# A change to a kernel

A Trainium2 kernel in Tile. Each change is traced through the code before it is run; then its result is given, and at the end why.

## The inputs

From the reference program:

~~~python
D_MODEL = 1024
BATCH = 1
SEQ = 512
DEPTH = 2
HEAD_DIM = 64
N_MIXERS = 4
GROUP_WIDTH = D_MODEL // N_MIXERS
RMS_EPS = 1e-6
ROPE_THETA = 500000.0
ROPE_DIM = HEAD_DIM // 4
NSA_HEADS = GROUP_WIDTH // HEAD_DIM
NSA_KV_DIM = HEAD_DIM
CMP_BLOCK = 32
CMP_STRIDE = 16
SEL_BLOCK = 64
SEL_TOP_N = 16
WINDOW = 512
SEL_Q_BLOCK = 64
WIN_Q_BLOCK = 128
FORCE_SCORE = 1e4
NSA_PROJ = GROUP_WIDTH + 6 * NSA_KV_DIM + 3 * NSA_HEADS
POOL_WINDOWS = (2, 4, 8, 16)
POOL_GROUP = GROUP_WIDTH // len(POOL_WINDOWS)
RWKV_HEADS = GROUP_WIDTH // HEAD_DIM
DECAY_LORA = 64
AAA_LORA = 64
MV_LORA = 32
GATE_LORA = 160
RWKV_GN_EPS = 64e-5
RWKV_PROJ = 3 * GROUP_WIDTH + DECAY_LORA + AAA_LORA + GATE_LORA
DIL_HEADS = GROUP_WIDTH // HEAD_DIM
DIL_PATTERNS = ((128, 1), (512, 4), (2048, 16))
DIL_Q_BLOCK = 128
DIL_PROJ = 3 * GROUP_WIDTH
IN_WIDTH = NSA_PROJ + GROUP_WIDTH + RWKV_PROJ + DIL_PROJ
N_EXPERTS = 16
N_EXPERT_GROUPS = 4
EXPERTS_PER_GROUP = N_EXPERTS // N_EXPERT_GROUPS
~~~

The reference program's inputs, by name, type and shape:

~~~text
x: float32 [1, 512, 1024]
c: float32 [1, 1024]
positions: int32 [1, 512]
ada_w: float32 [2, 1024, 6144]
ada_b: float32 [2, 6144]
norm_mix_g: float32 [2, 1024]
norm_ffn_g: float32 [2, 1024]
w_in: float32 [2, 1024, 2732]
w_out: float32 [2, 1024, 1024]
nsa_q_norm: float32 [2, 64]
nsa_k_norm: float32 [2, 3, 64]
nsa_cmp_pe: float32 [2, 2, 32, 64]
nsa_cmp_w1: float32 [2, 2, 2048, 64]
nsa_cmp_w2: float32 [2, 2, 64, 64]
pool_w: float32 [2, 4, 64, 64]
pool_scale: float32 [2, 256]
rwkv_mu: float32 [2, 1056]
rwkv_w0: float32 [2, 256]
rwkv_w2: float32 [2, 64, 256]
rwkv_a0: float32 [2, 256]
rwkv_a2: float32 [2, 64, 256]
rwkv_g2: float32 [2, 160, 256]
rwkv_k_k: float32 [2, 256]
rwkv_k_a: float32 [2, 256]
rwkv_r_k: float32 [2, 4, 64]
rwkv_ln_w: float32 [2, 256]
rwkv_ln_b: float32 [2, 256]
rwkv_v0: float32 [1, 256]
rwkv_v1: float32 [1, 256, 32]
rwkv_v2: float32 [1, 32, 256]
dil_q_norm: float32 [2, 64]
dil_k_norm: float32 [2, 64]
router_w: float32 [1024, 16]
router_b: float32 [16]
moe_w_gate: float32 [2, 16, 1024, 256]
moe_w_up: float32 [2, 16, 1024, 256]
moe_w_down: float32 [2, 16, 256, 1024]
~~~

## The kernel

This version passes the check below. Parts that the changes do not touch are left out, as marked.

~~~python
import math
from contextlib import ExitStack
from types import SimpleNamespace
import numpy as np
import concourse.bass as bass
import concourse.tile as tile
from concourse import mybir
from concourse._compat import with_exitstack
F32 = mybir.dt.float32
F32R = mybir.dt.float32r
BF = mybir.dt.bfloat16
I32 = mybir.dt.int32
U32 = mybir.dt.uint32
AF = mybir.ActivationFunctionType
OP = mybir.AluOpType
AX = mybir.AxisListType
PSUM = bass.MemoryType.PSUM
DRAM = bass.MemoryType.DRAM
L, D, S = 2, 1024, 512
NT = S // 128
NE, DE = 16, 256
NEG = -1e30
NG, NH = 39, 8
EPS = 1e-6
GN_EPS = 64e-5
EH = math.exp(-0.5)
BIG = 1e9
PROJ, ATT, WOUT, MOE = (900, 800), (300, 400), (600, 1600), (600, 1800)
HAM = 1
CSH = 600
CMAX = 3
ADP = 0
ADG = ("c0","hdone","hdone")
ADL = 0
ADE = "PPPPPPPP"
HWQ = 2
NQ = "VVAV"
SL = -1500
PP = 1
LD = (6,8,8,10,12,16,20,22,28)
PS = 1
KP = 2
XW = 0
XWQ = 2
FLY = 6
OV = 16
PRM = 6
NMX = 14
ET = 1
AT = 2
DN = 2
EU = 3
DEF = 0
AH = 3
PL = 0
NPA = 4
ORD = ("c2","t0","t1","t2")
QF = (1,0,0)
LOADS = (4,18,16,22)
Q_A, KC, VC, KS, VS, KW, VW, GL, UP, ZR = 0, 256, 320, 384, 448, 512, 576, 640, 652, 908
Z_R, Z_K, Z_V, Z_W, Z_A, Z_G = ZR, ZR + 256, ZR + 512, ZR + 768, ZR + 832, ZR + 896
Q_D = ZR + 1056
K_D, V_D = Q_D + 256, Q_D + 512
def _r(a, n):
    return list(range(a, a + n))
CHUNKS = {
# ... lines 67 to 113 left out
_CT = _const_tables()
CGROUPS = {
# ... lines 116 to 120 left out
_CO, _CN = {}, {}
# ... lines 122 to 127 left out
PCOLS = [("gmix", 8), ("mu", 9), ("w0", 2), ("a0", 2), ("kk", 2), ("ka", 2), ("rk", 2), ("lnw", 2),
         ("lnb", 2), ("v0", 2), ("psc", 2), ("gffn", 8)]
_PO = {}
# ... lines 131 to 134 left out
NPC = _o
def pack(inp):
# ... lines 137 to 149 left out
    a["w_out"] = np.ascontiguousarray(
        f["w_out"].reshape(L, 4, 2, 128, 2, 512).transpose(0, 4, 1, 3, 2, 5))
    gu = np.concatenate([f["moe_w_gate"], f["moe_w_up"]], -1).reshape(L, NE, 4, 2, 128, 512)
    a["w_gu"] = np.ascontiguousarray(gu.transpose(0, 1, 2, 4, 3, 5))
    dn = f["moe_w_down"].reshape(L, NE, 2, 128, 2, 512)
    a["w_dn"] = np.ascontiguousarray(dn.transpose(0, 1, 4, 3, 2, 5))
    def col(v, n):
        return v.reshape(L, n, 128).transpose(0, 2, 1)
# ... lines 158 to 179 left out
    rw = np.zeros((D, 32), np.float32)
    rw[:, :NE] = f["router_w"]
    a["rw"] = np.ascontiguousarray(rw.reshape(8, 128, 32).transpose(1, 0, 2))
    a["rb"] = np.ascontiguousarray(f["router_b"].reshape(1, NE))
    return a
def bc(ap, shape):
    return ap.to_broadcast(shape)
class _Clock:
    SEM = 130.0
    def __init__(self, nc):
        self.free = {}
        self.acc = {}
        self.pools = {}
        self.psum = set()
        self.form, self.lock = None, {"DVE": 0.0, "Pool": 0.0}
        self.dma = self.mark = 0.0
        self.off = False
        self.tick, self.cols, self.cold = 0.0, 0.0, True
        self.batch, self.batch_end = set(), 0.0
        nc.push_inst_callback(self.see)
    def alloc(self, tag, bufs, tile_):
        live = self.pools.setdefault(tag, [])
        base = 0.0
        if len(live) == bufs:
            n = min(live, key=self.last)
            base = self.last(n)
            live.remove(n)
            self.acc.pop(n, None)
        live.append(tile_.name)
        if tag in "ab":
            self.psum.add(tile_.name)
        self.acc[tile_.name] = [(0, 128, 0, 1 << 30, base, True, None)]
    def last(self, name):
        return max((a[4] for a in self.acc.get(name, ())), default=0.0)
    @staticmethod
    def region(ap):
        b = ap.bass_ap
        dims = [(int(x), int(y)) for x, y in b.ap]
        if len(dims) < 2:
            return b.tensor.name, 0, 128, 0, 1 << 30
        if dims[0][0] == 0 or "Tile" not in type(b.tensor).__name__:
            return b.tensor.name, 0, 128, 0, 1 << 30
        p0, lo = divmod(int(b.offset), dims[0][0])
        hi = lo + sum((n - 1) * st for st, n in dims[1:]) + 1
        return b.tensor.name, p0, p0 + dims[0][1], lo, hi
# ... lines 225 to 246 left out
    TICK, WARM = 10240 / 3, 3060.0
    def pass_time(self, t, cols=0.0):
        while t >= self.tick + self.TICK:
            self.cold = self.cols < self.WARM
            self.cols = 0.0
            self.tick += self.TICK
        self.cols += cols
# ... lines 254 to 331 left out
    def pe(self):
        return self.free.get("PE", 0.0)
class _Flag:
    done, ready = False, 0.0
class _Side(_Flag):
    def __init__(self, gen):
        self.gen, self.ready, self.wait, self.lead = gen, 0.0, None, None
class _Weaver:
    def __init__(self, clock):
        self.clock, self.sides = clock, []
        self.share, self.lead = PROJ
        self.streak = 0
    def spawn(self, gen, front=False, ready=0.0, lead=None):
        s = _Side(gen)
        s.lead = lead
        s.ready = max(self.clock.pe, ready)
        self.sides.insert(0 if front else len(self.sides), s)
        return s
    def _step(self, s):
        self.clock.mark = s.ready
        try:
            s.wait = next(s.gen)
        except StopIteration:
            s.done = True
            self.sides.remove(s)
        s.ready = self.clock.mark
    def _able(self):
        r = []
        for s in self.sides:
            if s.wait is not None and s.wait.done:
                s.ready, s.wait = max(s.ready, s.wait.ready), None
            if s.wait is None:
                r.append(s)
        return r
    def pace(self, p):
        self.share, self.lead = p
    def _run_ready(self, until=None):
        while until is None or self.clock.pe < until:
            for s in self._able():
                if s.ready + (self.lead if s.lead is None else s.lead) <= self.clock.pe:
                    self._step(s)
                    break
            else:
                return
    def _first(self):
        able = self._able()
        assert able, "streams wait for each other"
        self._step(min(able, key=lambda s: s.ready))
    def run(self, main):
        for r in main:
            self._run_ready(self.clock.pe + (CSH if self.clock.cold and self.streak < CMAX else self.share))
            self.streak = self.streak + 1 if self.clock.cold else 0
            while r is not None and not r.done:
                self._first()
                self._run_ready()
        while self.sides:
            self._first()
@with_exitstack
def fused(ctx: ExitStack, tc: tile.TileContext, A, out, dbg=None):
    nc = tc.nc
    V, SC, PE, GP, SY = nc.vector, nc.scalar, nc.tensor, nc.gpsimd, nc.sync
    ep = ctx.enter_context
    cst = ep(tc.tile_pool(name="cst", bufs=1))
    lay = ep(tc.tile_pool(name="lay", bufs=1))
    smp = ep(tc.tile_pool(name="smp", bufs=11))
    tip = ep(tc.tile_pool(name="tip", bufs=25))
    gp = ep(tc.tile_pool(name="gp", bufs=NG))
    hp = ep(tc.tile_pool(name="hp", bufs=NH))
    pa = ep(tc.tile_pool(name="pa", bufs=NPA, space=PSUM))
    pb = ep(tc.tile_pool(name="pb", bufs=8 - NPA, space=PSUM))
    dr = ep(tc.tile_pool(name="dr", bufs=1, space=DRAM))
    ep(tc.manual_schedule())
    K = _Clock(nc)
    W = _Weaver(K)
    def G(name, shape=(1024,), dt=F32):
        t_ = gp.tile([128] + list(shape), dt, name=name, tag="g")
        K.alloc("g", NG, t_)
        return t_
    def HG(name, shape=(512,), dt=F32):
        t_ = hp.tile([128] + list(shape), dt, name=name, tag="h")
        K.alloc("h", NH, t_)
        return t_
    def SM(name, w=128, dt=F32):
        return smp.tile([128, w], dt, name=name, tag="sm")
    def TI(name, w=64, dt=F32):
        return tip.tile([128, w], dt, name=name, tag="ti")
    def PA(name):
        t_ = pa.tile([128, 512], F32, name=name, tag="a")
        K.alloc("a", NPA, t_)
        return t_
    def PB(name):
        t_ = pb.tile([128, 512], F32, name=name, tag="b")
        K.alloc("b", 8 - NPA, t_)
        return t_
    def dump(name, ap):
        if dbg and name in dbg:
            GP.dma_start(dbg[name], ap)
    def row(src, off, n, parts=128):
        return bass.AP(tensor=src.tensor, offset=src.offset + off, ap=[[0, parts], [1, n]])
    def cgroup(name, tile_=None):
        n = _CN[name]
        t_ = tile_ if tile_ is not None else G("c_" + name)
        GP.dma_start(t_[:, :n], A["const_" + name])
        def get(k):
            g, o, w = _CO[k]
            assert g == name
            return t_[:, o:o + w]
        return get
    C = cgroup("base", cst.tile([128, _CN["base"]], F32, name="cbase"))
    ident = C("ident")
    one1 = cst.tile([128, 1], F32, name="one1")
    V.memset(one1, 1.0)
    oneb = cst.tile([128, 128], BF, name="oneb")
    V.memset(oneb, 1.0)
    xs_d = dr.tile([S, D], F32, name="xs_d")
    dtw = cst.tile([128, 4, 16, 3], BF, name="dtw")
    dti = cst.tile([128, 2, 4, 2], BF, name="dti")
    ioff = cst.tile([128, 2], F32, name="ioff")
    def load_x(src, q=None):
        r = []
        for t in range(NT):
            x_ = G("x")
            (q or SY).dma_start(x_, src[t * 128:(t + 1) * 128])
            r.append(x_)
        return r
    def rsqrt(x_, out_, n):
        xh, t_ = TI("rq_xh", n), TI("rq_t", n)
        V.tensor_scalar(xh, x_, -0.5, None, op0=OP.mult)
        V.tensor_scalar(out_.bitcast(I32), x_.bitcast(I32), 1, 0x7fffffff,
                        op0=OP.logical_shift_right, op1=OP.bitwise_xor)
        V.tensor_scalar(out_, out_, 1.835e-20, None, op0=OP.mult)
        for _ in range(3):
            V.tensor_tensor(t_, out_, out_, op=OP.mult)
            V.tensor_tensor(t_, t_, xh, op=OP.mult)
            V.scalar_tensor_tensor(out_, t_, 1.5, out_, op0=OP.add, op1=OP.mult)
# ... lines 467 to 475 left out
        for _ in range(3):
# ... lines 477 to 482 left out
    def split(src, h_, l_, eng=V):
        SC.activation(h_, src, AF.Copy)
        eng.tensor_tensor(l_, src, h_.bitcast(F32), op=OP.subtract)
    class Stream:
        def __init__(self, units, depth, ahead=1, raw=False, pool=0):
            self.u, self.depth, self.ahead, self.raw, self.cap = units, depth, ahead, raw, len(units)
            self.pool = pool
            self.nl = self.ns = self.i = 0
            self.loaded, self.ready = {}, {}
        def load(self, upto, q=SY):
            while self.nl < min(upto, self.cap):
                src, w = self.u[self.nl]
                v = G("raw")[:, :2 * w].rearrange("p (a b) -> p a b", a=2)
                q.dma_start(v, src)
                self.loaded[self.nl] = v
                self.nl += 1
        def presplit(self, upto, later=None):
            while self.ns < min(upto, self.cap):
                self.load(self.ns + 1)
                v, w = self.loaded.pop(self.ns), self.u[self.ns][1]
                h_ = G("wh", dt=F32R)[:, :2 * w].rearrange("p (a b) -> p a b", a=2)
                l_ = G("wl", dt=F32R)[:, :2 * w].rearrange("p (a b) -> p a b", a=2)
                eng = GP if self.pool and self.ns % self.pool == 0 else V
                if later is None:
                    split(v, h_, l_, eng)
                else:
                    SC.activation(h_, v, AF.Copy)
                    later.append((eng, l_, v, h_))
                self.ready[self.ns] = (h_, l_)
                self.ns += 1
        def get(self, later=None):
            i = self.i
            self.i += 1
            self.load(i + 1)
            if self.raw:
                self.load(i + 1 + self.depth)
                return self.loaded.pop(i)
            self.presplit(i + 1 + self.ahead, later)
            self.load(i + 1 + self.depth)
            return self.ready.pop(i)
    def mm3(o, sh, sl, mh, ml, first, last):
        PE.matmul(o, lhsT=sh, rhs=mh, start=first, stop=False)
        PE.matmul(o, lhsT=sh, rhs=ml, start=False, stop=False)
        PE.matmul(o, lhsT=sl, rhs=mh, start=False, stop=last)
    CORD = ["c0", "c1"] + list(ORD)
    def mix_units(l):
        u = [(A["win_" + n][l, k], len(CHUNKS[n])) for n in CORD for k in range(4)]
        return u + [(A["w_out"][l, j, k], 512) for j in range(2) for k in range(4)]
    def moe_units(l):
        u = []
        gu = lambda e, k: (A["w_gu"][l, e, k], 512)
        dn = lambda e, k: (A["w_dn"][l, e, k], 512)
        u += [gu(0, k) for k in range(4)]
        for e in range(NE):
            if e + 1 < NE:
                u += [gu(e + 1, k) for k in range(DN)]
            u += [dn(e, 0), dn(e, 1)]
            if e + 1 < NE:
                u += [gu(e + 1, k) for k in range(DN, 4)]
        return u
    cc_ = cst.tile([128, 8], F32, name="cc_")
    GP.dma_start(cc_, A["c"])
    zc = cst.tile([128, 8, 63], F32, name="zc")
    V.memset(zc, 0.0)
    th = TI("th", 8)
    SC.activation(th, cc_, AF.Tanh, scale=0.5)
    V.tensor_scalar(th, th, 0.5, 0.5, op0=OP.mult, op1=OP.add)
    V.tensor_tensor(zc[:, :, 31], th, cc_, op=OP.mult)
    MT = cst.tile([128, 512], F32, name="mt")
    MF = {(l, v): _Flag() for l in range(L) for v in range(6)}
    def mod_rows(l):
        GP.memset(MT, 0.0)
        GP.dma_start(MT[0:12], A["ada_b"][l])
        if l + 1 < L:
            GP.dma_start(MT[12:16], A["ada_b"][l + 1, 0:4])
# ... lines 558 to 592 left out
    on1 = cst.tile([128, 63], F32, name="on1")
    V.memset(on1, 0.0)
    V.memset(on1[:, 31:32], 1.0)
    def ada_pool(l, vs, *wait):
# ... lines 597 to 632 left out
        yield
    def brow(j):
        p_ = PB("brow")
        PE.matmul(p_, lhsT=bc(C("sel")[:, j:j + 1], [128, 128]), rhs=MT, start=True, stop=True)
        return p_
    def mcol(p_, j0, n):
        v_ = p_[:, 0:4 * n].rearrange("p (q j) -> p q j", q=4)
        for q in range(4):
            PE.matmul(v_[:, q], lhsT=MT[:, q * 128:(q + 1) * 128], rhs=C("sel")[:, j0:j0 + n], start=True, stop=True)
        return v_
    def qj(ap):
        return ap.rearrange("p (j q) -> p q j", j=2)
    rcs = cst.tile([128, 5, 16], F32, name="rcs")
    rsn = cst.tile([128, 5, 16], F32, name="rsn")
# ... lines 647 to 688 left out
    vfirst = cst.tile([128, 2, 512], F32, name="vfirst")
    def rope(v3, g, tt, np_=128):
        t1, t2 = SM("rp1"), SM("rp2")
        a1 = t1[:np_, :g * 16].rearrange("p (g c) -> p g c", g=g)
        a2 = t2[:np_, :g * 16].rearrange("p (g c) -> p g c", g=g)
        V.tensor_tensor(a1, v3[:, :, 0:16], bc(rcs[:np_, tt, None, :], [np_, g, 16]), op=OP.mult)
        V.tensor_tensor(a2[:, :, 0:8], v3[:, :, 8:16], bc(rsn[:np_, tt, None, 0:8], [np_, g, 8]), op=OP.mult)
        V.tensor_tensor(a2[:, :, 8:16], v3[:, :, 0:8], bc(rsn[:np_, tt, None, 8:16], [np_, g, 8]), op=OP.mult)
        V.tensor_tensor(v3[:, :, 0:16], a1, a2, op=OP.add)
    def square(x_, ms):
        m2 = TI("m2", 2)
        for j in range(2):
            SC.activation(PB("jk"), x_[:, j * 512:(j + 1) * 512], AF.Square, accum_out=m2[:, j:j + 1])
        V.tensor_tensor(ms, m2[:, 0:1], m2[:, 1:2], op=OP.add)
    def rms(xt, n=NT):
        ms = TI("ms", n)
        for t in range(n):
            if t % 2:
                V.tensor_tensor_reduce(G("jk"), xt[t], xt[t], 1.0, 0.0, op0=OP.mult, op1=OP.add,
                                       accum_out=ms[:, t:t + 1])
            else:
                square(xt[t], ms[:, t:t + 1])
        V.tensor_scalar(ms, ms, 1.0 / D, EPS, op0=OP.mult, op1=OP.add)
        rs_ = TI("rs_", n)
        rsqrt(ms, rs_, n)
        return rs_
    pars = {}
    def params(l, q=GP):
        P_ = pars[l] = SimpleNamespace()
        pc = lay.tile([128, NPC], F32, name="pc")
        q.dma_start(pc, A["pcol"][l])
        def col(name, i=0, n=1):
            o, _ = _PO[name]
            return pc[:, o + i:o + i + n]
        pr = lay.tile([128, 384], F32, name="pr")
# ... lines 724 to 733 left out
        omm = lay.tile([128, 9], F32, name="omm")
        hv = lay.tile([128, 10], F32, name="hv")
        def scaled():
            V.tensor_scalar(omm, col("mu", 0, 9), -1.0, 1.0, op0=OP.mult, op1=OP.add)
            for i, nm in enumerate(("w0", "a0", "v0", "ka")):
                V.tensor_scalar(hv[:, 2 * i:2 * i + 2], col(nm, 0, 2), 0.5, None, op0=OP.mult)
            V.tensor_scalar(hv[:, 8:10], hv[:, 6:8], -1.0, 1.0, op0=OP.mult, op1=OP.add)
            V.tensor_scalar(pr[:, 0:64], pr[:, 0:64], -0.125, None, op0=OP.mult)
            V.tensor_scalar(pr[:, 192:256], pr[:, 192:256], -0.125, None, op0=OP.mult)
        P_.col, P_.pr, P_.lw, P_.omm, P_.hv, P_.scaled = col, pr, lw_, omm, hv, scaled
    def layer(l, xt, mixs, moes, nmixs):
        last = l + 1 == L
        P_ = pars.pop(l)
# ... lines 747 to 764 left out
        def transposed(k):
            tp = PB("tp")
            for t in range(NT):
                PE.transpose(tp[:, t * 128:(t + 1) * 128], xt[t][:, k * 128:(k + 1) * 128], ident)
            return tp
# ... lines 770 to 790 left out
            def raise_(k):
                tp = transposed(k)
                if k % 2:
                    V.tensor_copy(hf[k // 2][:, k % 2], tp)
                else:
                    SC.activation(hf[k // 2][:, k % 2], tp, AF.Copy)
            def cols(jj):
                mcv = mcol(PB("mc"), 0, 4)
                hs_ = slice(4 * jj, 4 * jj + 4)
                V.scalar_tensor_tensor(A1[:, hs_], mcv[:, :, 2 + jj], 1.0, col("gmix", 4 * jj, 4), op0=OP.add, op1=OP.mult)
                V.tensor_copy(B1[:, hs_], mcv[:, :, jj])
            def upper_half():
                yield from ada_first(1)
                cols(1)
                yield
                yield from part_of(range(4, 8))
# ... lines 807 to 860 left out
        def shift(u, z, mi, np_=128):
            SC.activation(u[:np_], z[:np_], AF.Copy, scale=omm[:np_, mi:mi + 1])
            V.scalar_tensor_tensor(u[:np_, 1:], z[:np_, 0:511], col("mu", mi)[:np_], u[:np_, 1:],
                                   op0=OP.mult, op1=OP.add)
# ... lines 865 to 882 left out
        def mix_tiles(k):
            if k not in mixH:
                h_, l_ = mixt[k // 2] = G("mH", (2, 512), F32R), G("mL", (2, 512), F32R)
                for j in range(2):
                    mixH[2 * (k // 2) + j], mixL[2 * (k // 2) + j] = h_[:, j], l_[:, j]
        R = cgroup("rwkv")
# ... lines 889 to 924 left out
        def c64(ap):
            return ap.rearrange("p (c i) -> p c i", c=8)
        AR = [G("ar", (8, 2, 64)) for _ in range(2)]
        BK = [G("bk", (8, 2, 64)) for _ in range(2)]
        bv = G("bv", (2, 512))
        pcs = [lay.tile([128, 8], F32, name=f"pcs{i}") for i in range(2)]
# ... lines 931 to 971 left out
        def bonus(i, lw, k_, v_side):
            V.scalar_tensor_tensor(lw, zr[:, i], col("rk", i), k_, op0=OP.mult, op1=OP.mult)
            yield v_side
            yield
            bs = PB("bs")
            PE.matmul(bs, lhsT=R("bones"), rhs=lw, start=True, stop=True)
            V.tensor_tensor(bv[:, i], bs, zv[:, i], op=OP.mult)
        LM = [G("lm", (8, 2, 64)) for _ in range(2)]
        RR = [G("rr", (8, 2, 64)) for _ in range(2)]
        Y, XX = G("Y", (2, 8, 64)), G("X", (2, 8, 64))
        TZ = HG("tz").rearrange("p (r a b) -> p r a b", r=2, a=8)
# ... lines 983 to 986 left out
            def flip(o, i_):
                V.transpose(out=o.rearrange("p a b -> p (a b)"), in_=i_.rearrange("p a b -> p (a b)"))
# ... lines 989 to 1014 left out
                def blocks(ap, odd):
                    return ap.rearrange("p a (n j b) -> p a n j b", j=2, b=b)[:, :, :, odd]
                def cell(ap, o0, q, odd):
                    return ap[o0:o0 + 64, q].rearrange("p (n j b) -> p n j b", j=2, b=b)[:, :, odd]
# ... lines 1019 to 1048 left out
        BKT, UV = {}, {}
# ... lines 1050 to 1089 left out
        def rwkv(kk_side, v_side):
# ... lines 1091 to 1149 left out
            for c in range(8):
# ... lines 1151 to 1180 left out
                if c < 7:
# ... lines 1182 to 1194 left out
                    st[c + 1] = sn
                outs_.append(W.spawn(chunk_out(c)))
                if c % 4 == 3:
                    gns.append(W.spawn(group_norm(c // 4, outs_[c - 3:])))
                yield
            for o_ in gns:
# ... lines 1201 to 1216 left out
            for i in range(2):
                SC.activation(mixH[4 + i], sq[:, i], AF.Copy)
                yield
                V.tensor_tensor(mixL[4 + i], sq[:, i], mixH[4 + i].bitcast(F32), op=OP.subtract)
                yield
        gate = G("gate", (2, 512))
        def rwkv_gate():
            for z_, n_ in ((zg, 128), (zgt_t, 32)):
                SC.activation(z_[:n_], z_[:n_], AF.Tanh, scale=0.5)
                V.tensor_scalar(z_[:n_], z_[:n_], 0.5, 0.5, op0=OP.mult, op1=OP.add)
            yield
            for i in range(2):
                ic = slice(i * 128, (i + 1) * 128)
                gps = PB("gps")
                PE.matmul(gps, lhsT=g2a[:, ic], rhs=zg, start=True, stop=False)
                PE.matmul(gps, lhsT=g2b[:, ic], rhs=zgt_t[0:32], start=False, stop=True)
                SC.activation(gate[:, i], gps, AF.Copy)
                yield
        def pool(pu):
# ... lines 1236 to 1268 left out
        def qkprep(raws, ng, dst):
# ... lines 1270 to 1280 left out
            for t in range(NT):
# ... lines 1282 to 1301 left out
                if t % 2 == 0:
                    qk_ = G("qk", (2, 4, 128))
                SC.activation(qk_[:, t % 2].rearrange("p a b -> p (a b)"), tp, AF.Copy)
                dst.append(qk_[:, t % 2])
                yield
        def compress(kv):
# ... lines 1308 to 1334 left out
            VB = lay.tile([128, 256], F32, name="vbt")
# ... lines 1336 to 1353 left out
            kct = lay.tile([128, 32], F32, name="kct")
            V.tensor_copy(kct, ktp[:, 0:32])
            fin["kct"], fin["VB"] = kct, VB
        v_side = W.spawn(rwkv_v())
        kk_side = W.spawn(rwkv_kk(), front=True)
        gate_side = _Flag()
        rk_side = W.spawn(rwkv(kk_side, v_side), front=True)
        def chunk_c2():
            pu, kv = G("pu", (2, 512)), G("kv")
            GP.dma_start(kv[:, 512:544], A["pe"][l])
            yield from cchunk("c2", lambda c, p: SC.activation((pu[:, 0], pu[:, 1], kv[:, 0:512])[c], p, AF.Copy))
            sides["pool"] = W.spawn(pool(pu))
            sides["cmp"] = W.spawn(compress(kv), front=QF[2])
        vd, vsw, sides = [], [], {}
        vdt = [G("vdt") for _ in range(2)]
        vd = [vdt[t // 2][:, (t % 2) * 300:(t % 2) * 300 + 300] for t in range(NT)]
        vsw = [vdt[t // 2][:, 600 + (t % 2) * 128:728 + (t % 2) * 128] for t in range(NT)]
        gates = lay.tile([128, 4, 12], F32, name="gates")
        zgt_t = lay.tile([32, 512], F32, name="zgt_t")
        def ev_t2(t, p):
            SC.activation(vd[t], p[:, :300], AF.Copy)
        def post_t2():
            xp = PB("xgt")
            for t in range(NT):
                SC.activation(gates[:, t], vd[t][:, 256:268], AF.Tanh, scale=0.5)
                PE.transpose(xp[0:32, t * 128:(t + 1) * 128], vd[t][:, 268:300], ident)
            V.tensor_scalar(gates, gates, 0.5, 0.5, op0=OP.mult, op1=OP.add)
            shift(zgt_t, xp, 8, 32)
            yield
            yield from rwkv_gate()
            gate_side.done = True
        def chunk_t2():
            yield from tchunk("t2", ev_t2)
            W.spawn(post_t2(), front=True)
        QA, QD = [], []
        def chunk_t0():
            rawA = [G("rawA", (2, 512)) for _ in range(2)]
            def ev_t0(t, p):
                SC.activation(rawA[t // 2][:, t % 2, 0:384], p[:, 0:384], AF.Copy)
                SC.activation(vsw[t], p[:, 384:512], AF.Copy)
            yield from tchunk("t0", ev_t0)
            sides["qa"] = W.spawn(qkprep(rawA, 6, QA), front=QF[0])
        def chunk_t1():
            rawD = [G("rawD", (2, 512)) for _ in range(2)]
            yield from tchunk("t1", lambda t, p: SC.activation(rawD[t // 2][:, t % 2], p, AF.Copy))
            sides["qd"] = W.spawn(qkprep(rawD, 8, QD), front=QF[1])
        for n_ in ORD:
            yield from {"c2": chunk_c2, "t0": chunk_t0, "t1": chunk_t1, "t2": chunk_t2}[n_]()
        pool_side, cmp_side, qa_side, qd_side = (sides[n_] for n_ in ("pool", "cmp", "qa", "qd"))
        hdone.done = True
        if not ADP:
            W.spawn(ada(l, [(l, v) for v in (2, 4, 3, 5)] + ([] if last else [(l + 1, 1), (l + 1, 0)])))
        W.pace(ATT)
        yield cmp_side
        yield qa_side
        yield qd_side
        AC = cgroup("attn")
# ... lines 1411 to 1442 left out
        def cmp_out(i, sm):
            ctp = PB("ctp")
            PE.transpose(ctp[:, 0:128], sm, ident)
            CP[i] = SM("cpt")
            V.tensor_copy(CP[i], ctp[:, 0:128])
            yield
        def soft(i, kind, hp, br):
            n = (i + 1) * 128
            Q = QA if kind == 0 else QD
# ... lines 1452 to 1454 left out
            P = G("P", (2, 512))
# ... lines 1456 to 1468 left out
        def tpose(i, kind, hp, br, P, den):
# ... lines 1470 to 1474 left out
            for par in range(2):
                SC.activation(P[:, par, :n], P[:, par, :n], AF.Copy, scale=w_[:, par:par + 1])
            yield
            pt = PT[i, kind, hp, br] = G("pt", (2, 512))
            for par in range(2):
# ... lines 1480 to 1483 left out
                if par:
                    SC.activation(pt[:, par, :n], tp[:, :n], AF.Copy)
                else:
                    V.tensor_copy(pt[:, par, :n], tp[:, :n])
        def pv(i, kind, hp):
            if outs:
                yield outs[-1]
            outs.append(_Flag())
            me = outs[-1]
            o = PB("o")
# ... lines 1494 to 1506 left out
            ts_ = slice(i * 128, (i + 1) * 128)
            SC.activation(mixH[k][:, ts_], o[:, 0:128], AF.Copy)
            yield
            V.tensor_tensor(mixL[k][:, ts_], o[:, 0:128], mixH[k][:, ts_].bitcast(F32), op=OP.subtract)
            me.done, me.ready = True, K.pe
        RP = SimpleNamespace()
        ncol = None if last else lay.tile([128, 16], F32, name="ncol")
        def next_cols():
            for v in (1, 0):
                yield MF[l + 1, v]
            V.tensor_copy(ncol.rearrange("p (v j q) -> p q v j", v=2, j=2),
                          mcol(PB("mc"), 12, 4).rearrange("p q (v j) -> p q v j", v=2))
        def router_prep():
            MC = cgroup("moe")
# ... lines 1521 to 1524 left out
            rbt = cm_[:, 256:272]
            SY.dma_start(rbt, row(A["rb"], 0, NE))
            RP.A2 = G("A2", (2, 512))
            SY.dma_start(RP.A2, row(A["prow"], l * 1408 + 384, 1024))
            yield
            RP.trib = lay.tile([128, 128], BF, name="trib")
            V.tensor_copy(RP.trib, MC("tri"))
            RP.iob = lay.tile([128, 128], BF, name="iob")
            V.tensor_copy(RP.iob, MC("iota1"))
            RP.rb5 = lay.tile([128, 16], F32, name="rb5")
            V.tensor_scalar(RP.rb5, rbt, 0.5, None, op0=OP.add)
            RP.w16 = lay.tile([128, 4], F32, name="w16")
# ... lines 1537 to 1539 left out
            for jj in range(2):
                SC.activation(RP.g1s[:, jj], brow(4 + jj), AF.Copy)
                yield
            yield MF[l, 4]
# ... lines 1544 to 1555 left out
            RP.rbias = lay.tile([128, 16], F32, name="rbias")
            V.tensor_copy(RP.rbias, rbp[:, 0:16])
            RP.B2 = G("B2", (2, 512))
            for jj in range(2):
                yield
                V.scalar_tensor_tensor(RP.A2[:, jj], brow(8 + jj), 1.0, RP.A2[:, jj], op0=OP.add, op1=OP.mult)
                SC.activation(RP.B2[:, jj], brow(6 + jj), AF.Copy)
        pairs = []
        for i in (0, 3, 1, 2):
            pairs += [(i, 0, 0, 0), (i, 0, 0, 1), (i, 0, 1, 0), (i, 0, 1, 1), (i, 1, 0, 0), (i, 1, 1, 0)]
        def cmp_branch(i):
            sm = yield from cmp_soft(i)
            yield
            yield from cmp_out(i, sm)
        def pair(p, other, cmp):
            r = soft(*p)
            yield
            yield from tpose(*p, *r)
            if p[1] or p[3]:
                yield other
                yield cmp
                yield from pv(*p[:3])
            yield
        run_ = []
        for j in range(0, len(pairs), 6):
            i = pairs[j][0]
            cmp = W.spawn(cmp_branch(i))
            if j == 18:
                mixs.cap = len(mixs.u)
                mixs.load(27)
                def early_split():
                    later = []
                    mixs.presplit(25, later)
                    yield
                    for eng, l_, v, h_ in later:
                        eng.tensor_tensor(l_, v, h_.bitcast(F32), op=OP.subtract)
                split_side = W.spawn(early_split())
                if not last:
                    W.spawn(next_cols())
                prep_side = W.spawn(router_prep(), front=True)
            for p in pairs[j:j + 6]:
                run_.append(W.spawn(pair(p, run_[-1] if p[3] else None, cmp)))
                yield
                if len(run_) >= FLY:
                    yield run_[-FLY]
        for p in run_:
            yield p
        yield rk_side
        yield pool_side
        yield prep_side
        yield split_side
        W.pace(WOUT)
        xt, XQ, HQ = RP.x, (SY, GP, SC)[XWQ], (SY, GP, SC)[HWQ]
        h2d = dr.tile([S, D], F32, name=f"h2d{l}")
        dst = out if last else xs_d
        rsl = lay.tile([128, 4], F32, name="rsl")
        lgt = lay.tile([128, 64], F32, name="lgt")
        ms2 = lay.tile([128, 4, 2], F32, name="ms2")
        rank = lay.tile([128, 64], F32, name="rank")
        mb = lay.tile([128, 64], BF, name="mb")
        hs = {}
        oh, hsides, normed, tanhed = {}, {}, {}, _Flag()
        def half(t, q):
            xT_ = HG("xT")
            tp = PB("tp2")
            for k in range(4):
                PE.transpose(tp[:, k * 128:(k + 1) * 128], xt[t][:, (4 * q + k) * 128:(4 * q + k + 1) * 128], ident)
            SC.activation(xT_, tp, AF.Copy)
            yield hsides.get((t, q - 1))
            lg = PB("lg")
            for k in range(4):
                PE.matmul(lg[:, 0:16], lhsT=xT_[:, k * 128:(k + 1) * 128], rhs=RP.rwa[:, 4 * q + k], start=k == 0,
                          stop=k == 3)
            yield
            ls_ = lgt[:, t * 16:(t + 1) * 16]
            if q:
                V.tensor_tensor(ls_, ls_, lg[:, 0:16], op=OP.add)
            else:
                V.tensor_copy(ls_, lg[:, 0:16])
        def norm(t, after):
            ms, rs = TI("ms", 1), rsl[:, t:t + 1]
            V.tensor_scalar(ms, ms2[:, t, 0:1], ms2[:, t, 1:2], EPS, op0=OP.add, op1=OP.add)
            yield
            yield from rsqrt_cols(ms, rs, 1)
            after.done, after.ready = True, K.mark
            if NQ[t] == "A":
                SC.activation(hs[t], hs[t], AF.Copy, scale=rs)
                yield
                for j in range(PP):
                    w_ = 1024 // PP
                    js = slice(j * w_, (j + 1) * w_)
                    GP.tensor_tensor(hs[t][:, js], hs[t][:, js], RP.B2.rearrange("p a b -> p (a b)")[:, js], op=OP.add)
            else:
                if t == 3:
                    yield tanhed
                for j in range(2):
                    js = slice(j * 512, (j + 1) * 512)
                    V.scalar_tensor_tensor(hs[t][:, js], hs[t][:, js], rs, RP.B2[:, j], op0=OP.mult, op1=OP.add)
                    if t < 3:
                        yield
            HQ.dma_start(h2d[t * 128:(t + 1) * 128], hs[t])
            if XW == 0 and t == KP:
                keep(xt[:t + 1])
        def keep(xs, t0=0):
            for i, x_ in enumerate(xs):
                XQ.dma_start(dst[(t0 + i) * 128:(t0 + i + 1) * 128], x_)
        def onehot(e, ts, js=(0, 1)):
            if e not in oh:
                oh[e] = HG("oh", (2, 4, 128), BF)
            for j in js:
                for t in ts:
                    V.tensor_scalar(oh[e][:, j, t], RP.iob, rank[:, t * 16 + e + j:t * 16 + e + j + 1], None,
                                    op0=OP.is_equal)
        late = []
        def route():
            lg3 = lgt.rearrange("p (t e) -> p t e", t=4)
            V.tensor_tensor(lg3, lg3, bc(rsl[:, :, None], [128, 4, 16]), op=OP.mult)
            yield
            V.tensor_tensor(lg3, lg3, bc(RP.rbias[:, None, :], [128, 4, 16]), op=OP.add)
            yield
            aff, sel = TI("aff"), TI("sel")
            SC.activation(aff, lgt, AF.Tanh, scale=0.5)
            tanhed.done = True
            yield
            V.scalar_tensor_tensor(sel.rearrange("p (t e) -> p t e", t=4), aff.rearrange("p (t e) -> p t e", t=4),
                                   0.5, bc(RP.rb5[:, None, :], [128, 4, 16]), op0=OP.mult, op1=OP.add)
            yield
            sg4 = sel.rearrange("p (g e) -> p g e", e=4)
            prs = SM("prs")
            p6 = prs[:, 0:96].rearrange("p (g e) -> p g e", e=6)
            V.tensor_tensor(p6[:, :, 0:3], sg4[:, :, 0:3], sg4[:, :, 1:4], op=OP.add)
            V.tensor_tensor(p6[:, :, 3:5], sg4[:, :, 0:2], sg4[:, :, 2:4], op=OP.add)
            V.tensor_tensor(p6[:, :, 5], sg4[:, :, 0], sg4[:, :, 3], op=OP.add)
            yield
            gsc, gmx, gix, ob = TI("gsc", 16), TI("gmx", 4), TI("gix", 4), TI("ob", 16)
            g3, o3 = gsc.rearrange("p (t g) -> p t g", t=4), ob.rearrange("p (t g) -> p t g", t=4)
            V.tensor_reduce(gsc, p6, axis=AX.X, op=OP.max)
            yield
            V.tensor_reduce(gmx, g3, axis=AX.X, op=OP.max)
            yield
            V.tensor_tensor(o3, g3, bc(gmx[:, :, None], [128, 4, 4]), op=OP.is_equal)
            yield
            V.tensor_tensor(o3, o3, bc(RP.w16[:, None, :], [128, 4, 4]), op=OP.mult)
            yield
            V.tensor_reduce(gix, o3, axis=AX.X, op=OP.max)
            yield
            V.tensor_tensor(o3, o3, bc(gix[:, :, None], [128, 4, 4]), op=OP.not_equal)
            yield
            V.scalar_tensor_tensor(sg4, bc(ob[:, :, None], [128, 16, 4]), -BIG, sg4, op0=OP.mult, op1=OP.add)
            yield
            m8, i8 = TI("m8", 32), TI("i8", 32, U32)
            for j in range(NT):
                V.max(m8[:, 8 * j:8 * j + 8], sel[:, 16 * j:16 * j + 16])
            yield
            for j in range(NT):
                V.max_index(i8[:, 8 * j:8 * j + 8], m8[:, 8 * j:8 * j + 8], sel[:, 16 * j:16 * j + 16])
            yield
            o12 = SM("o12")
            V.tensor_tensor(o12.rearrange("p (k t e) -> p k t e", k=2, t=4),
                            bc(C("i16")[:, None, None, :], [128, 2, 4, 16]),
                            bc(i8.rearrange("p (t k) -> p k t", t=4)[:, 0:2, :, None], [128, 2, 4, 16]), op=OP.is_equal)
            yield
            V.tensor_tensor(mb, o12[:, 0:64], o12[:, 64:128], op=OP.add)
            yield
            rps = PB("rps")
            for t in range(NT):
                rs_ = slice(t * 16, t * 16 + 16)
                PE.matmul(rps[:, rs_], lhsT=RP.trib, rhs=mb[:, t * 16:(t + 1) * 16], start=True, stop=t == 0)
                for u in range(t):
                    PE.matmul(rps[:, rs_], lhsT=oneb, rhs=mb[:, u * 16:(u + 1) * 16], start=False, stop=u == t - 1)
            V.scalar_tensor_tensor(rank, rps[:, 0:64], 1.0, mb, op0=OP.add, op1=OP.mult)
            late.append(aff)
        def weights():
            aff = late[0]
            V.tensor_scalar(aff, aff, 0.5, 0.5, op0=OP.mult, op1=OP.add)
            V.tensor_tensor(aff, aff, mb, op=OP.mult)
            gsum = TI("gsum", 4)
            a3 = aff.rearrange("p (t e) -> p t e", t=4)
            V.tensor_reduce(gsum, a3, axis=AX.X, op=OP.add)
            V.reciprocal(gsum, gsum)
            V.tensor_tensor(a3, a3, bc(gsum[:, :, None], [128, 4, 16]), op=OP.mult)
            for j in range(3):
                V.tensor_copy(dtw[:, :, :, j], a3)
                if j < 2:
                    V.tensor_tensor(a3, a3, dtw[:, :, :, j], op=OP.subtract)
        for jj in range(2):
            js = slice(jj * 512, (jj + 1) * 512)
            def evac(t, p_):
                y_ = HG("wo")
                K.mark = 0.0
                V.tensor_tensor(y_, p_, RP.g1s[:, jj], op=OP.mult)
                V.tensor_tensor(xt[t][:, js], xt[t][:, js], y_, op=OP.add)
                SC.activation(PB("jk"), xt[t][:, js], AF.Square, scale=1.0 / 32, accum_out=ms2[:, t, jj:jj + 1])
                mk = K.mark
                if jj:
                    GP.tensor_tensor(hs[t][:, js], xt[t][:, js], RP.A2[:, 1], op=OP.mult)
                    mk = max(mk, K.mark) if t < 3 else mk
                    normed[t] = _Flag()
                    W.spawn(norm(t, normed[t]), front=True, ready=mk, lead=SL)
                hsides[t, jj] = W.spawn(half(t, jj), front=True, ready=mk, lead=None if t < 3 else 0)
            def part(ps, t, wh, wl, u):
                ts_ = slice(t * 128, (t + 1) * 128)
                for i in range(2):
                    k = 2 * u + i
                    mm3(ps, mixH[k][:, ts_], mixL[k][:, ts_], wh[:, i], wl[:, i], k == 0, k == 7)
            if jj == 0:
                moes.load(LD[0])
                ps = [PA("wo") for _ in range(NT)]
                for u in range(4):
                    mixs.ahead = u + 1
                    w_ = mixs.get()
                    for t in range(NT):
                        part(ps[t], t, *w_, u)
                        if u == 3:
# ... lines 1770 to 1772 left out
            else:
                us = [mixs.get() for _ in range(4)]
                for t in range(NT):
                    ps = PA("wo")
                    hs[t] = G("h2")
                    GP.tensor_tensor(hs[t][:, 0:512], xt[t][:, 0:512], RP.A2[:, 0], op=OP.mult)
                    for u in range(4):
                        part(ps, t, *us[u], u)
                        if t == PS and u:
                            moes.presplit(u)
                        if t == 3 and u == 2:
                            yield normed[2]
                        yield
                    evac(t, ps)
                    moes.load(LD[2 + t])
                del us, w_
        moes.load(LD[6])
        yield normed[3]
        g2s = G("g2s", (2, 512))
        for jj in range(2):
            SC.activation(g2s[:, jj], brow(10 + jj), AF.Copy)
        for t in (2, 3):
            yield hsides[t, 1]
        route_side = W.spawn(route(), front=True, lead=SL)
        if PS > 3:
            moes.presplit(3)
        yield route_side
        moes.load(LD[7])
        W.pace(MOE)
        info = {}
        idx = lay.tile([128, 16, 2], I32, name="idx")
        wt = lay.tile([128, 16], F32, name="wt")
        def slots(e0, e1):
            sps = PB("sps")
            n = e1 - e0
            s3 = sps[:, :2 * n].rearrange("p (e c) -> p e c", c=2)
            for e in range(e0, e1):
                for t in range(NT):
                    for j in range(2):
                        PE.matmul(s3[:, e - e0], lhsT=oh[e - e % 2][:, e % 2, t], rhs=dti[:, j, t],
                                  start=t + j == 0, stop=t == 3 and j == 1)
                info[e] = (idx[:, e, 0:1], idx[:, e, 1:2], wt[:, e:e + 1])
            V.tensor_tensor(idx[:, e0:e1], s3, bc(ioff[:, None, :], [128, n, 2]), op=OP.add)
        def slot_weights(e0, e1):
            sps = PB("swt")
            n = e1 - e0
            s3 = sps[:, :3 * n].rearrange("p (e c) -> p e c", c=3)
            for e in range(e0, e1):
                for t in range(NT):
                    PE.matmul(s3[:, e - e0], lhsT=oh[e - e % 2][:, e % 2, t], rhs=dtw[:, t, e], start=t == 0,
                              stop=t == 3)
            V.tensor_reduce(wt[:, e0:e1], s3, axis=AX.X, op=OP.add)
        ga, eT, gu, act = {}, {}, {}, {}
        def gather(e):
            g_ = G("ga")
            GP.indirect_dma_start(out=g_, out_offset=None, in_=h2d,
                                  in_offset=bass.IndirectOffsetOnAxis(ap=info[e][0], axis=0))
            ga[e] = g_
        for e in range(2):
            onehot(0, range(NT), (e,))
            slots(e, e + 1)
            gather(e)
        onehot(2, range(NT))
        slots(2, 4)
        keep(xt if XW == 1 else xt[KP + 1:], 0 if XW == 1 else KP + 1)
        weights()
        slot_weights(0, 4)
        SF = {e: _Flag() for e in range(4, NE, 2)}
        def more_slots(e0, e1):
            for e in range(e0, e1, 2):
                onehot(e, range(NT))
                yield
                slots(e, e + 2)
                slot_weights(e, e + 2)
                oh.pop(e)
                SF[e].done, SF[e].ready = True, K.mark
                yield
        def etrans(e):
            g_ = ga.pop(e)
            h_, l_ = G("eh", (8, 128), F32R), G("el", (8, 128), F32R)
            for q in range(2):
                tp = PB("etp")
                for kk in range(4):
                    k = q * 4 + kk
                    PE.transpose(tp[:, kk * 128:(kk + 1) * 128], g_[:, k * 128:(k + 1) * 128], ident)
                qs = slice(4 * q, 4 * q + 4)
                split(tp, h_[:, qs].rearrange("p a b -> p (a b)"), l_[:, qs].rearrange("p a b -> p (a b)"))
            eT[e] = (h_, l_)
# ... lines 1861 to 1879 left out
        def atrans(e):
            ac = act.pop(e)
            tp = PB("atp")
            for kk in range(2):
                PE.transpose(tp[:, kk * 128:(kk + 1) * 128], ac[:, kk * 128:(kk + 1) * 128], ident)
            hl = HG("ahl", (2, 2, 128), F32R)
            split(tp[:, 0:256], hl[:, 0].rearrange("p a b -> p (a b)"), hl[:, 1].rearrange("p a b -> p (a b)"))
            act[e] = hl
        def down(e):
            hl = act.pop(e)
            yo = G("yo")
            for jj in range(2):
                wh, wl = moes.get()
                dp = PA("dp")
                for i in range(2):
                    mm3(dp, hl[:, 0, i], hl[:, 1, i], wh[:, i], wl[:, i], i == 0, i == 1)
                V.tensor_tensor(yo[:, jj * 512:(jj + 1) * 512], dp, g2s[:, jj], op=OP.mult)
            GP.indirect_dma_start(out=dst, out_offset=bass.IndirectOffsetOnAxis(ap=info[e][1], axis=0),
                                  in_=yo, in_offset=None, bounds_check=S - 1, oob_is_err=False, compute_op=OP.add)
        cmax = lay.tile([128, 1], I32, name="cmax")
        def counts():
            cnp = PB("cnt")
            for t in range(NT):
                PE.matmul(cnp[:, 0:16], lhsT=oneb, rhs=mb[:, t * 16:(t + 1) * 16], start=t == 0, stop=t == 3)
            cmf = TI("cmf", 1)
            V.tensor_reduce(cmf, cnp[:, 0:16], axis=AX.X, op=OP.max)
            V.tensor_copy(cmax, cmf)
        def overflow():
            over = nc.values_load(cmax[0:1, 0:1], min_val=0, max_val=S)
            with tc.If(over > 128):
                ec = lay.tile([128, 16], F32, name="ec")
                GP.iota(ec, pattern=[[1, 16]], base=0, channel_multiplier=0, allow_small_or_imprecise_dtypes=True)
                with tc.For_i(0, NE, 1) as e:
                    em, re_, t_ = TI("em", 16), TI("re_", 4), TI("ot")
                    V.tensor_scalar(em, ec, 0.0, None, op0=OP.is_equal)
# ... lines 1915 to 1929 left out
                    for _ in range(1, NT):
                        V.tensor_scalar(re_, re_, 128.0, None, op0=OP.subtract)
                        sps = PB("sps")
                        oh = HG("oh", (4, 128), BF)
                        for t in range(NT):
                            V.tensor_scalar(oh[:, t], RP.iob, re_[:, t:t + 1], None, op0=OP.is_equal)
                        swt = PB("swt")
                        for t in range(NT):
                            for j in range(2):
                                PE.matmul(sps[:, 0:2], lhsT=oh[:, t], rhs=dti[:, j, t], start=t + j == 0,
                                          stop=t == 3 and j == 1)
                            PE.matmul(swt[:, 0:3], lhsT=oh[:, t], rhs=de[:, t * 3:(t + 1) * 3], start=t == 0,
                                      stop=t == 3)
                        idx_, wt_o = TI("oix", 2, I32), TI("owt", 1)
# ... lines 1944 to 1963 left out
                        tp = PB("atp")
                        for kk in range(2):
                            PE.transpose(tp[:, kk * 128:(kk + 1) * 128], ac[:, kk * 128:(kk + 1) * 128], ident)
                        V.tensor_copy(aT[:, 0:256], tp[:, 0:256])
                        for jj in range(2):
                            wt_ = wts_[jj]
                            SY.dma_start(wt_, A["w_dn"][l, bass.ds(e, 1), jj].rearrange("o p a b -> (o p) a b"))
                            dp = PA("dp")
                            for i in range(2):
                                PE.matmul(dp, lhsT=aT[:, i * 128:(i + 1) * 128], rhs=wt_[:, i], start=i == 0,
                                          stop=i == 1)
                            V.tensor_tensor(yo[:, jj * 512:(jj + 1) * 512], dp, g2s[:, jj], op=OP.mult)
                        GP.indirect_dma_start(out=dst, out_offset=bass.IndirectOffsetOnAxis(ap=idx_[:, 1:2], axis=0),
                                              in_=yo, in_offset=None, bounds_check=S - 1, oob_is_err=False,
                                              compute_op=OP.add)
        for _ in more_slots(4, 8):
            pass
        W.spawn(more_slots(8, NE))
        if XW == 2:
            keep(xt)
        etrans(0)
        moes.load(LD[8], SC)
        for u in range(4):
            if u == 3 and ET:
                gather(2)
                etrans(1)
            gateup(0, u)
            moes.load(moes.i + LOADS[2])
            yield
        for e in range(NE):
            if e + 2 + ET in SF:
                yield SF[e + 2 + ET]
            if e + 2 + ET < NE:
                gather(e + 2 + ET)
            if e == 2:
# ... lines 1999 to 2005 left out
            if e == 13 and not last:
                P2 = pars[l + 1]
                P2.scaled()
                P2.A1, P2.B1 = lay.tile([128, 8], F32, name="nA1"), ncol[:, 0:8]
                V.scalar_tensor_tensor(P2.A1, ncol[:, 8:16], 1.0, P2.col("gmix", 0, 8), op0=OP.add, op1=OP.mult)
            for u in range(4):
                if e + 1 < NE:
                    if u == EU and e + 2 < NE:
                        etrans(e + 2)
                    gateup(e + 1, u)
                if u + 1 == AT:
                    yield
                    atrans(e)
# ... lines 2019 to 2035 left out
        def normed_(ts):
            ms_ = ms[:, ts[0]:ts[-1] + 1]
            V.tensor_scalar(ms_, ms_, 1.0 / D, EPS, op0=OP.mult, op1=OP.add)
            for _ in rsqrt_cols(ms_, rsn_[:, ts[0]:ts[-1] + 1], len(ts)):
                pass
            for u in ts:
                x_ = G("xn")
                if u % 2:
                    V.tensor_scalar(x_, xt[u], rsn_[:, u:u + 1], None, op0=OP.mult)
                else:
                    SC.activation(x_, xt[u], AF.Copy, scale=rsn_[:, u:u + 1])
                xn[u] = x_
        xn = {}
# ... lines 2049 to 2054 left out
    def program():
        xt = load_x(A["x"])
        params(0)
        ms = [Stream(mix_units(l), 3) for l in range(L)]
        for m_ in ms:
            m_.cap = 24
        es = [Stream(moe_units(l), LOADS[2] - 1, ahead=AH, pool=PL) for l in range(L)]
        for l in range(L):
            yield from layer(l, xt, ms[l], es[l], ms[l + 1] if l + 1 < L else None)
            xt = nxt[-1] if nxt else None
    W.run(program())
    nc.pop_inst_callback()
def kernel(**inputs):
# ... lines 2068 to 2073 left out
    args = {k: nc.dram_tensor(k, a.shape, _mybir.dt.from_np(a.dtype), kind="ExternalInput").ap()
            for k, a in arrays.items()}
    o = nc.dram_tensor("out_0_dram", (S, D), _mybir.dt.float32, kind="ExternalOutput").ap()
# ... lines 2077 to 2081 left out
~~~

## The check

Each version is built for the chip and then run in the instruction-level simulator with its race detector on. The run must end, and the outputs must be finite and agree with the reference within bounds. A version can fail by a data race, a semaphore race, a deadlock, NaN or inf, wrong values, a read of memory that it has not written, or a refusal by the build. The simulator fills memory that was never written with NaN and refuses most reads of bytes that still belong to an earlier tile. Tile gives a tile its slot at its first write; tiles of one tag take their slots in the order in which the code first writes them, while other ready work may be reordered; a deadlock over slots is found when the kernel is built.

## Change 1, to the kernel above

~~~diff
--- before.py
+++ after.py
@@ -33,7 +33,7 @@
 ADG = ("c0","hdone","hdone")
 ADL = 0
 ADE = "PPPPPPPP"
-HWQ = 2
+HWQ = 1
 NQ = "VVAV"
 SL = -1500
 PP = 1
@@ -47,7 +47,7 @@
 PRM = 6
 NMX = 14
 ET = 1
-AT = 2
+AT = 1
 DN = 2
 EU = 3
 DEF = 0
@@ -1614,7 +1614,7 @@
         rank = lay.tile([128, 64], F32, name="rank")
         mb = lay.tile([128, 64], BF, name="mb")
         hs = {}
-        oh, hsides, normed, tanhed = {}, {}, {}, _Flag()
+        oh, hsides, normed, rowed, tanhed = {}, {}, {}, {}, _Flag()
         def half(t, q):
             xT_ = HG("xT")
             tp = PB("tp2")
@@ -1676,6 +1676,8 @@
             aff, sel = TI("aff"), TI("sel")
             SC.activation(aff, lgt, AF.Tanh, scale=0.5)
             tanhed.done = True
+            for jj in range(2):
+                SC.activation(g2s[:, jj], g2p[jj], AF.Copy)
             yield
             V.scalar_tensor_tensor(sel.rearrange("p (t e) -> p t e", t=4), aff.rearrange("p (t e) -> p t e", t=4),
                                    0.5, bc(RP.rb5[:, None, :], [128, 4, 16]), op0=OP.mult, op1=OP.add)
@@ -1751,7 +1753,7 @@
                     GP.tensor_tensor(hs[t][:, js], xt[t][:, js], RP.A2[:, 1], op=OP.mult)
                     mk = max(mk, K.mark) if t < 3 else mk
                     normed[t] = _Flag()
-                    W.spawn(norm(t, normed[t]), front=True, ready=mk, lead=SL)
+                    rowed[t] = W.spawn(norm(t, normed[t]), front=True, ready=mk, lead=SL)
                 hsides[t, jj] = W.spawn(half(t, jj), front=True, ready=mk, lead=None if t < 3 else 0)
             def part(ps, t, wh, wl, u):
                 ts_ = slice(t * 128, (t + 1) * 128)
@@ -1789,14 +1791,15 @@
         moes.load(LD[6])
         yield normed[3]
         g2s = G("g2s", (2, 512))
-        for jj in range(2):
-            SC.activation(g2s[:, jj], brow(10 + jj), AF.Copy)
         for t in (2, 3):
             yield hsides[t, 1]
+        g2p = [brow(10 + jj) for jj in range(2)]
         route_side = W.spawn(route(), front=True, lead=SL)
         if PS > 3:
             moes.presplit(3)
         yield route_side
+        for t in range(NT):
+            yield rowed[t]
         moes.load(LD[7])
         W.pace(MOE)
         info = {}
@@ -1838,8 +1841,8 @@
         weights()
         slot_weights(0, 4)
         SF = {e: _Flag() for e in range(4, NE, 2)}
-        def more_slots(e0, e1):
-            for e in range(e0, e1, 2):
+        def more_slots():
+            for e in range(4, NE, 2):
                 onehot(e, range(NT))
                 yield
                 slots(e, e + 2)
@@ -1976,9 +1979,7 @@
                         GP.indirect_dma_start(out=dst, out_offset=bass.IndirectOffsetOnAxis(ap=idx_[:, 1:2], axis=0),
                                               in_=yo, in_offset=None, bounds_check=S - 1, oob_is_err=False,
                                               compute_op=OP.add)
-        for _ in more_slots(4, 8):
-            pass
-        W.spawn(more_slots(8, NE))
+        W.spawn(more_slots())
         if XW == 2:
             keep(xt)
         etrans(0)
~~~

### Trace

1. The hunks in order.
 - `HWQ = 1`: `HQ` becomes `GP`, so the h2d row stores go on the Pool queue.
 - `AT = 1`: `atrans(e)` runs after u=0 and not u=1 (tags "b" and "h", dict `act`).
 - `rowed` is a new dict of sides.
 - `route()` now copies `g2p[0]`, `g2p[1]` (PSUM tag "b") into `g2s` (tag "g") on ScalarE.
 - `rowed[t] = W.spawn(norm(...))` keeps the side object.
 - The two `brow(10 + jj)` calls move after the `hsides` waits and stay unevacuated until route; waits on `rowed[t]` are added after `yield route_side`.
 - `more_slots()` takes e = 4, 6, ..., 14, and is spawned only; the inline run over 4..8 is gone.

2. `HWQ = 1`. `(SY, GP, SC)[1]` is `GP`. The line is `HQ.dma_start(h2d[t * 128:(t + 1) * 128], hs[t])`: F32 to F32, no transpose, so the Pool queue can take it. The consumer `GP.indirect_dma_start(out=g_, ..., in_=h2d, ...)` now shares that queue. Question: does the shared queue leave the gather unordered against the store? The Trainium skill's DMA page says two DMAs through one engine are not ordered and that only the completion semaphore orders them. `h2d` is `dr.tile([S, D], ...)`, a pool tile, so accesses to it are tracked as read-after-write and a wait on the store's completion is generated, provided the store is traced before the gather. Step 5 tests that proviso.

3. Writers of `hs[t]` before the store. For t=2 (`NQ[2]` is "A") ScalarE scales and `GP.tensor_tensor` adds B2, followed by the store on the same Pool queue. For t = 0, 1, 3 VectorE writes both halves. All go through the tracked tile `hs[t]`. Can Pool's in-order queue form a cycle with the t=3 store? That store waits for VectorE ops emitted before it, and those read `rs`, `RP.B2` and `hs[3]`, whose Pool products were emitted in `evac`, earlier. Every wait points backwards in emitted order, so no cycle arises.

4. `g2s` and `g2p` names. `route` is a closure; `g2s = G(...)` and `g2p = [...]` are assigned in `layer` before `W.spawn(route(), ...)`, and a generator body starts only when stepped. Both names exist at the first read. The PSUM rows are written by `PE.matmul(p_, ..., rhs=MT, ...)` inside `brow`, before the copy. ScalarE reads PSUM legally, [128,512] fp32 into [128,512] of `g2s`. MT rows 10 and 11 were already read at this stage in the earlier order, and the move only makes the read later. The next whole write of MT, `mod_rows`' memset, is not shown with its caller, but the move lies within the same layer's tail, ahead of the MoE.

5. Ordering of stores and gathers. Loop: main yields `route_side`, then `rowed[0..3]`. `spawn` returns `s`, a `_Side`, which is a `_Flag`; `_step` sets `s.done` at StopIteration, that is after the h2d store and, for t=2, `keep(xt[:3])`. Could `rowed[3]` wait for ever? `norm(3)` stops at `yield tanhed`; `tanhed.done = True` is set in route, which main has already waited for. Then `_able` clears the wait and the side runs to its end. So all four stores are traced before `gather(0)`, which closes the proviso of step 2.

6. PSUM slots of tag "b": `8 - NPA` = 4. Held from the `brow` calls: two. Before the copies route issues two VectorE ops and the Tanh, none with a PB. Which other streams could take PB tiles in that gap? `half` takes `tp2` and `lg`; halves (2,1) and (3,1) are finished by the `hsides` waits, and the t=0 and t=1 halves are older front sides that route already relies on through `lgt`. Even one more half would need two slots, 2 + 2 = 4, and both of its tiles are read in its own steps. `norm` shows no PB (`rsqrt_cols` is left out). `rps` is written after the two copies, so its slot comes from tiles whose readers precede it.

7. Would holding `g2p` as a Python list pin the two slots? A release depends on a tile's accessors, not on references. After the ScalarE copies no accessor remains, so the banks return for `rps`, `sps` and `swt`.

8. Slot order of tag "g". `g2s` is first written in route and not before it. Between the old and new places the printed code first-writes no other "g" tile: `half` uses HG, `norm` uses TI, and `PS > 3` is false with PS = 1. The next load, `moes.load(LD[7])`, follows both. The sequence in "g" is therefore the same, and each slot wait still points at earlier readers. The last read of `g2s`, in `down` and in overflow, is much later and sees both halves written.

9. `tanhed` and the added copies. The flag is set and the copies are issued in one step with no yield between, so `norm(3)` cannot interpose. On ScalarE the copies come behind Tanh; `aff` is a separate tile. Copy and Tanh are independent and change no value.

10. `more_slots` without the inline run. Who writes `info[e]` and `idx` before each gather? e = 0, 1: `slots(e, e + 1)`. e = 2, 3: `slots(2, 4)`. gather(2) is before the main loop, gather(3) at e=0. At e=1, `e + 2 + ET` = 4 is in SF: `yield SF[4]`, set after `slots(4, 6)` and `slot_weights(4, 6)`. At e=2, gather(5) uses the same pair. e=3 waits SF[6], e=5 SF[8], and the last at e=11 waits SF[14]; e=12 gathers 15. Every even index from 4 has a wait, so removing the inline run removes no needed guarantee. `wt` for 4..7 is written in the same step as the flag, so a use in `gateup` (left out) of expert 4 follows its gather.

11. HG slots, NH = 8. The side writes `oh[4]`, yields, and reads it in `slots` and `slot_weights`. Only one such tile is open at a time, as for 8..14 before, beside `ahl` and whatever `gateup` uses, unseen. The printed main code reaches `yield SF[4]` at e=1 after one `ahl` (expert 0). The count from `gateup` is not printed, so this stays the least visible point.

12. `AT = 1`. e=0: gateup(1,0), yield, `atrans(0)` pops `act[0]`, writes `hl`, stores it back; then u=1 and down (its call is left out). `moe_units` places dn(e) after DN = 2 gate chunks, so down follows u=1, after atrans. `act[0]` comes from the gateup(0, u) calls before the loop; the assignment is left out. `atrans` takes no stream unit, so the order of `moes.get()` is untouched. e=15: gateup is skipped and atrans still precedes down.

13. Weighing. No fault was found in the printed lines. The riskiest new access is the gather of `h2d` behind stores on the same Pool queue, closed by `yield rowed[t]` together with the tracked `h2d` tile. Smaller doubts remain over the unseen `gateup` HG use and the two held PSUM banks. The forecast is that the build completes and the outputs agree.

Verdict before the run: it passes the check (chance of passing: 85 in 100).

### Result

The version passed the check.

## Why change 1 passed

A near version produced NaN or inf:

~~~text
NonfiniteError: h2d0_3824 has 14336 nan elements, 10.9375% of the runs that the gather moves
~~~

From that version to this one:

~~~diff
--- before.py
+++ after.py
@@ -1615,5 +1615,5 @@
         mb = lay.tile([128, 64], BF, name="mb")
         hs = {}
-        oh, hsides, normed, tanhed = {}, {}, {}, _Flag()
+        oh, hsides, normed, rowed, tanhed = {}, {}, {}, {}, _Flag()
         def half(t, q):
             xT_ = HG("xT")
@@ -1754,5 +1754,5 @@
                     mk = max(mk, K.mark) if t < 3 else mk
                     normed[t] = _Flag()
-                    W.spawn(norm(t, normed[t]), front=True, ready=mk, lead=SL)
+                    rowed[t] = W.spawn(norm(t, normed[t]), front=True, ready=mk, lead=SL)
                 hsides[t, jj] = W.spawn(half(t, jj), front=True, ready=mk, lead=None if t < 3 else 0)
             def part(ps, t, wh, wl, u):
@@ -1799,4 +1799,6 @@
             moes.presplit(3)
         yield route_side
+        for t in range(NT):
+            yield rowed[t]
         moes.load(LD[7])
         W.pace(MOE)
~~~

The easiest place to break is the gather of `h2d`. `normed[t]` is set inside `norm` right after `rsqrt_cols`, well before `HQ.dma_start(h2d[t * 128:(t + 1) * 128], hs[t])`, so main's `yield normed[3]` does not cover the store. The lines that hold are `rowed[t] = W.spawn(norm(t, normed[t]), ...)` and `for t in range(NT): yield rowed[t]`. A `_Side` is done only at StopIteration, so all four stores are traced before `gather(0)`, and each gather then waits for them.

The near version lacks only these lines and the `rowed` dict, and its gather found 14336 NaN elements in `h2d0`. At 1024 per row that is 14 of the 128 rows gathered (10.9375%): rows never written when the gather ran. A store traced after the gather gives that gather nothing to wait for; the store would instead wait for the gather. The message does not say which `t` the rows belong to; likely it is t = 3, whose side also stops at `yield tanhed`.

The kernel before the change has no such wait either. There only the order in which the weaver stepped `norm` and main put the stores first. Which of the other edits upset that order is not pinned by the message. The rule comes from the code and the message: a dependency is tracked only from an access already traced.

On a chip. No chip run of this version is shown, and a pass in the simulator leaves that open.

The trace in hindsight. The forecast was right and step 5 decided it, with step 2 setting the proviso: the store must be traced before the gather.

Step 3 is false in "whose Pool products were emitted in `evac`". Only `hs[3][:, 512:]` is; `hs[3][:, 0:512]` is written before the u loop, `RP.B2` by ScalarE, and `rs` comes from the `rsqrt_cols` call. All are still earlier, so its finding stands.

The run settles the doubts over the two held banks (step 6) and the HG slots beside the unseen `gateup` (step 11). Step 12 rested on the left-out calls of `down` and the unseen write of `act`, step 4 on the unseen caller of `mod_rows`, and step 6 on `rsqrt_cols`.

To carry over. When a change reorders side streams that trace stores into a DRAM tile, check that the stream doing the gather waits for a flag set after the last store is traced, and not for one set midway through the writer.
